# A change to a kernel

A Trainium2 kernel in Tile. Each change is traced through the code before it is run; then its result is given, and at the end why.

## The inputs

From the reference program:

~~~python
D_MODEL = 1024
BATCH = 1
SEQ = 512
DEPTH = 1
GRID_W = 64
CTX_LEN = 256
D_A = D_MODEL
HEAD_A = 64
H_A = D_A // HEAD_A
R_W = 64
R_A = 64
R_G = 128
SHIFT_W = 3
GN_EPS = 64e-5
D_B = D_MODEL
CHUNK = 128
G_B = 8
C_B = D_B // G_B
N_EXP = 16
CAP_FACTOR = 2
D_FF = 2 * D_MODEL
N_RWKV = 3 * D_A + 2 * R_W + 2 * R_A + R_G
N_IN = N_RWKV + 2 * D_B + 2 * D_MODEL
ALPHA = (2 * DEPTH) ** 0.25
BETA = (8 * DEPTH) ** -0.25
LN_EPS = 1e-5
kernel_name = "hybrid_rwkv7_gmlp_ecmoe_diffusion_block"
_first_inputs = setup_inputs
_narrow_inputs = setup_inputs
~~~

The reference program's inputs, by name, type and shape:

~~~text
x: float32 [1, 512, 1024]
c: float32 [1, 1024]
ctx: float32 [1, 256, 1024]
c_ctx: float32 [1024]
ada_w: float32 [1, 1024, 6144]
ada_b: float32 [1, 6144]
w_in: float32 [1, 1024, 7552]
shift_conv: float32 [1, 3, 3456]
w0: float32 [1, 2, 1024]
w2: float32 [1, 2, 64, 1024]
a0: float32 [1, 2, 1024]
a2: float32 [1, 2, 64, 1024]
g2: float32 [1, 128, 1024]
k_k: float32 [1, 1024]
k_a: float32 [1, 1024]
r_k: float32 [1, 16, 64]
lnx_g: float32 [1, 1024]
lnx_b: float32 [1, 1024]
sgu_ln_g: float32 [1, 1024]
sgu_ln_b: float32 [1, 1024]
sgu_w: float32 [1, 8, 128, 128]
sgu_b: float32 [1, 8, 128]
w_branch_a: float32 [1, 1024, 1024]
w_branch_b: float32 [1, 1024, 1024]
w_out: float32 [1, 1024, 1024]
ln1_g: float32 [1, 1024]
ln1_b: float32 [1, 1024]
router_w: float32 [1, 1024, 16]
exp_w1: float32 [1, 16, 1024, 2048]
exp_w3: float32 [1, 16, 1024, 2048]
exp_w2: float32 [1, 16, 2048, 1024]
ln2_g: float32 [1, 1024]
ln2_b: float32 [1, 1024]
~~~

## The kernel

This version passes the check below. Parts that the changes do not touch are left out, as marked.

~~~python
from contextlib import ExitStack
import concourse.bass as bass
import concourse.tile as tile
from concourse import mybir
from concourse._compat import with_exitstack
F32 = mybir.dt.float32
F32R = mybir.dt.float32r
I32 = mybir.dt.int32
AF = mybir.ActivationFunctionType
OP = mybir.AluOpType
AX = mybir.AxisListType
PSUM = bass.MemoryType.PSUM
DRAM = bass.MemoryType.DRAM
D = 1024
KT = 8
TL = 512
TC = 256
TT = TL + TC
C = 64
NCX = TC // C
NCL = TL // C
NC = NCX + NCL
NE = 16
ALPHA = 2.0 ** 0.25
# ... lines 25 to 36 stand in the diff
@with_exitstack
def block_kernel(es: ExitStack, tc, x, ctx, cT, ada_w, ada_b, pc, rows, w_ch, w_vs, w2, a2, g2, sgu_w,
                 wba, wbb, w_out, rw, e1, e3, e2, out):
    nc = tc.nc
    V, S, G, PE, SY = nc.vector, nc.scalar, nc.gpsimd, nc.tensor, nc.sync
    cp = es.enter_context(tc.tile_pool(name="const", bufs=1))
    sm = es.enter_context(tc.tile_pool(name="small", bufs=2))
    keep = es.enter_context(tc.tile_pool(name="keep", bufs=1))
    big_cm = tc.tile_pool(name="big", bufs=1)
    big = big_cm.__enter__()
    pp = es.enter_context(tc.tile_pool(name="ps", bufs=8, space=PSUM))
    dp = es.enter_context(tc.tile_pool(name="dr", bufs=1, space=DRAM))
# ... lines 49 to 53 left out
    def T(shape, name="t", dt=F32):
        return big.tile(shape, dt, name=nm(name), tag="big", bufs=NBIG)
    def K(shape, name="t", dt=F32):
        return keep.tile(shape, dt, name=nm(name), tag="keep", bufs=NKEEP)
    def P(name="p"):
        return pp.tile([128, 512], F32, name=nm(name), tag="ps")
    def mm(o, l, r, start=True, stop=True):
        PE.matmul(o, l, r, start=start, stop=stop, skip_group_check=True)
    def mm3(o, l, r, start, stop):
        mm(o, l[0], r[0], start, False)
        mm(o, l[0], r[1], False, False)
        mm(o, l[1], r[0], False, stop)
    cTt = cp.tile([128, KT, 2], F32, name="cTt")
    SY.dma_start(cTt, cT)
    pcol = cp.tile([128, NPC], F32, name="pcol")
    SY.dma_start(pcol, pc)
    def col(name, i):
        j = PC[name] + i
        return pcol[:, j:j + 1]
    jp = T([128, 128], "jp", I32)
    G.iota(jp, pattern=[[1, 128]], base=0, channel_multiplier=-1)
    ident = cp.tile([128, 128], F32, name="ident")
    V.tensor_scalar(ident, jp, 0.0, None, op0=OP.is_equal)
# ... lines 77 to 82 left out
    for h in (0, 64):
        G.iota(jd[h:h + 64], pattern=[[1, 64]], base=0, channel_multiplier=-1)
        G.iota(js[h:h + 64], pattern=[[1, 64]], base=0, channel_multiplier=1)
# ... lines 86 to 88 left out
    V.tensor_scalar(mS, jd, 0.0, None, op0=OP.is_gt)
    V.tensor_scalar(mF, jd, 0.0, None, op0=OP.is_ge)
    V.tensor_scalar(mR, js, 63.0, None, op0=OP.is_lt)
    rmask = T([128, TT], "rmask")
    G.memset(rmask, 1.0)
    G.memset(rmask[:, ::C], 0.0)
    iotas = cp.tile([128, 64], F32, name="iotas")
    G.iota(iotas, pattern=[[1, 64]], base=1, channel_multiplier=0, allow_small_or_imprecise_dtypes=True)
# ... lines 97 to 99 left out
    V.tensor_scalar(hka, hka, 0.5, None, op0=OP.mult)
    V.tensor_scalar(omka, pcol[:, PC["k_a"]:PC["k_a"] + 8], -1.0, 1.0, op0=OP.mult, op1=OP.add)
# ... lines 102 to 105 left out
    def rstd(v, n, eps, scale=1.0):
# ... lines 107 to 109 left out
        V.tensor_scalar(a, v, scale, eps, op0=OP.mult, op1=OP.add)
        V.tensor_scalar(t.bitcast(I32), a.bitcast(I32), 1, None, op0=OP.logical_shift_right)
# ... lines 112 to 176 left out
    for i in range(6):
        xt = T([128, D], "x")
        SY.dma_start(xt, ctx[i * 128:(i + 1) * 128, :] if i < 2 else x[(i - 2) * 128:(i - 1) * 128, :])
        xts.append(xt)
    def ada_load(n):
        ws = []
        for q in range(4):
            w = T([128, 2, 512], "adaw")
            SY.dma_start(w, ada_w[:, 2 * q:2 * q + 2, n * 512:(n + 1) * 512])
            ws.append(w)
        return ws
    def ada_chunk(ws):
        p = P("ada")
        for k in range(KT):
            g = k % 4
            mm(p[32 * g:32 * g + 32, :], sP[:, k, :], ws[k // 2][:, k % 2, :], start=(k < 4), stop=(k >= 4))
        a = T([128, 512], "adao")
        S.activation(a, p, AF.Copy)
# ... lines 195 to 199 left out
    for i in range(6):
        V.tensor_scalar(xts[i], xts[i], mv6[:, i, 0:1], r6[:, i:i + 1], op0=OP.subtract, op1=OP.mult)
    def ada_cols(n):
        a = ada_chunk(aw.pop(n))
# ... lines 204 to 208 left out
        V.tensor_reduce(dst, p.rearrange("p (b g m) -> p b m g", b=4, g=4)[:, :, 0:2, :], AX.X, OP.add)
        V.tensor_tensor(dst, dst, adab_col[:, which, b0:b0 + 4, None].to_broadcast([128, 4, 2]), OP.add)
        if which == 1:
            V.tensor_scalar(dst, dst, 1.0, None, op0=OP.add)
# ... lines 213 to 222 left out
    plain, zi, late = {}, {}, {"row": [], "wi": 0}
    na = 0
    for t, j in UNITS:
        zi[t, j] = len(wsrc)
        wsrc.append((wbb[j] if t == "b" else w_ch[{"u": 27, "s": 43, "a": 35}[t] + j]).rearrange("p k n -> p (k n)"))
        plain[len(wsrc)] = lambda w, k=na: ada_part(k, w)
        wsrc.append(ada_w[:, na % 8, 2048 + (na // 8) * 1024:3072 + (na // 8) * 1024])
        na += 1
    zw = WStream(wsrc, ahead=2, pre=2, plain=plain)
    zw.load_to(3)
    w2p, a2p = [], []
    for d in range(2):
        for lst, src, nme in ((w2p, w2, "w2p"), (a2p, a2, "a2p")):
            t = T([128, D], nme)
            for h in (0, 64):
                SY.dma_start(t[h:h + 64, :], src[d])
            lst.append(t)
    hL = [[K([128, 2, TL], "hL", F32R) for _ in range(4)] for _ in range(2)]
    hC = [[K([128, 4, TC], "hC", F32R) for _ in range(2)] for _ in range(2)]
    def hl(k):
        return hL[0][k // 2][:, k % 2, :], hL[1][k // 2][:, k % 2, :]
    def hc(k):
        return hC[0][k // 4][:, k % 4, :], hC[1][k // 4][:, k % 4, :]
    def pair_w(lst):
        for d in range(2):
            t = lst[d]
            lst[d] = w = K([128, D], "wp", F32R)
            S.activation(w, t, AF.Copy)
# ... lines 251 to 266 stand in the diff
            ada_cols(k // 4)
            ada_cols(k // 4 + 2)
            if k:
                zw.step()
        for (dst, i0, n, j) in ((hl(k), 2, 4, 0), (hc(k), 0, 2, 1)):
            p = P("ht")
            w = n * 128
            for i in range(n):
                PE.transpose(p[:, i * 128:i * 128 + 128], xts[i0 + i][:, k * 128:k * 128 + 128], ident)
            t = T([128, TL], "hf")
            V.tensor_scalar(t[:, :w], p[:, :w], md[:, 1, k, j:j + 1], md[:, 0, k, j:j + 1], op0=OP.mult, op1=OP.add)
            S.activation(dst[0], t[:, :w], AF.Copy)
            G.tensor_tensor(dst[1], t[:, :w], dst[0].bitcast(F32), OP.subtract)
    def zmm(w, want_ctx):
# ... lines 281 to 283 left out
        for k in range(KT):
            st, sp = k == 0, k == KT - 1
            hh, hlo = hl(k)
            mm(pl, wh[:, k, :], hh, st, False)
            mm(pl, wh[:, k, :], hlo, False, False)
            if want_ctx:
                ch_, cl = hc(k)
                mm(pc_[:, :TC], wh[:, k, :], ch_, st, False)
                mm(pc_[:, :TC], wh[:, k, :], cl, False, False)
                mm(pc_[:, :TC], wl[:, k, :], ch_, False, sp)
            mm(pl, wl[:, k, :], hh, False, sp)
        return pl, pc_
    def shifted(n, want_ctx, name):
        return shift_in(n, zmm(zw.get(n), want_ctx), name)
    def shift_in(n, ps, name):
# ... lines 299 to 301 left out
        o = T([128, TT if want_ctx else TL], name)
        w0c, w1c, w2c = (col("shift", i * 27 + t) for i in range(3))
        parts = [x for x in ((pc_, 0, TC), (pl, TC if want_ctx else 0, TL)) if x[0] is not None]
        for (pz, off, n) in parts:
            S.activation(o[:, off:off + n], pz[:, :n], AF.Identity, scale=w1c)
        for (pz, off, n) in parts:
            V.scalar_tensor_tensor(o[:, off + 1:off + n], pz[:, 0:n - 1], w0c, o[:, off + 1:off + n],
                                   op0=OP.mult, op1=OP.add)
            V.scalar_tensor_tensor(o[:, off:off + n - 1], pz[:, 1:n], w2c, o[:, off:off + n - 1],
                                   op0=OP.mult, op1=OP.add)
# ... lines 312 to 318 left out
    sdg = cp.tile([128, TL], F32, name="sdg")
# ... lines 320 to 324 left out
    Vd = [dp.tile([TT, D], F32, name=f"Vd{d}") for d in range(2)]
    Bd = dp.tile([KT, 128, TL], F32, name="Bd")
    spills = []
    def flush():
        for a, b in spills:
            SY.dma_start(a, b)
# ... lines 331 to 333 left out
    def both(l, r):
        p1, p2 = P("b1"), P("b2")
        mm(p1, l, r[:, TC:TT])
        mm(p2[:, :TC], l, r[:, 0:TC])
        return ((p2[:, :TC], slice(0, TC)), (p1, slice(TC, TT)))
    st_ = {}
    def z_k(ct, part):
        if part == 0:
            st_[ct] = {"ps": zmm(zw.get(3 + 3 * ct), True)}
        else:
            st_[ct]["k"] = shift_in(3 + 3 * ct, st_[ct].pop("ps"), "kt")
    def z_sq(ct):
        s = st_[ct]
        s["sq"] = T([128, TT], "sq")
        S.activation(s["sq"], s["k"], AF.Square, scale=col("k_k", ct))
    def z_v(ct, part=0):
        st_[ct]["v"] = shifted(5 + 3 * ct, True, "vt")
    def z_r(ct):
        st_[ct]["r"] = shifted(4 + 3 * ct, False, "rt")
    def prep_a(ct, d):
        s = st_[ct]
        cs = slice(ct * 128, ct * 128 + 128)
        p2 = P("b2")
# ... lines 357 to 366 stand in the diff
        for o, p, q, bias in s.pop(("ev", d)):
            t = s[o, d] = T([128, TT], o)
            S.activation(t[:, TC:], p, AF.Tanh, scale=0.5, bias=bias)
            S.activation(t[:, :TC], q, AF.Tanh, scale=0.5, bias=bias)
    def rev(ap, d):
        return ap[:, ::-1] if d else ap
    def prep_scan(ct, d):
        s = st_[ct]
        a, sg = s["a", d], s["g", d]
        V.tensor_scalar(sg, sg, 1.0, None, op0=OP.add)
        L = s["L", d] = T([128, TT], "L")
        V.tensor_tensor_scan(L, rmask, rev(sg, d), 0.0, OP.mult, OP.add)
        kd = s["kd", d] = T([128, TT], "kd")
        S.activation(kd, a, AF.Identity, scale=col("k_a", ct), bias=omka[:, ct:ct + 1])
        Ge = s["Ge", d] = T([128, NC, C + 1], "Ge")
        G.memset(Ge[:, :, 0:1], 1.0)
        S.activation(Ge[:, :, 1:], ch(L), AF.Exp, scale=-0.5 * DEC)
        S.activation(L, L, AF.Exp, scale=0.5 * DEC)
        S.activation(gC[:, d, :, ct], Ge[:, :, C], AF.Copy)
# ... lines 386 to 388 left out
    def prep_akk(ct, d):
        s = st_[ct]
        V.scalar_tensor_tensor(s["a", d], s["a", d], 1.0, s["sq"], op0=OP.add, op1=OP.mult)
    def prep_ro(ct, d):
# ... lines 393 to 399 left out
        spills.append((Rd_[d, ct], ro))
    def prep_rk(ct):
        s = st_[ct]
        s["rk"] = T([128, TL], "rk")
        V.scalar_tensor_tensor(s["rk"], s["r"], col("r_k", ct), s["kd", 0][:, TC:], op0=OP.mult, op1=OP.mult)
    def prep_sg(ct, d):
        s = st_[ct]
        kd, sg = s.pop(("kd", d)), s.pop(("g", d))
        V.tensor_mul(sg, s["L", d], rev(kd, d))
        for e in range(2):
            h = slice(e * 64, e * 64 + 64)
            spills.append((Xd_[d, ct, h, :, 1 - e, :], ch(sg)[h]))
    def prep_al(ct, d):
        s = st_[ct]
        kk, Ge = s["sq"], s.pop(("Ge", d))
        al = T([128, NC, C], "al")
        V.tensor_mul(al, Ge[:, :, 0:C], ch(kk) if d == 0 else ch(kk)[:, ::-1, ::-1])
        spills.append((Ad_[d, ct], al))
    def prep_L(ct, d):
        s = st_[ct]
        L, a = s.pop(("L", d)), s.pop(("a", d))
        V.scalar_tensor_tensor(L, L, 0.5, rev(a, d), op0=OP.mult, op1=OP.mult)
        for e in range(2):
            h = slice(e * 64, e * 64 + 64)
            spills.append((Xd_[d, ct, h, :, e, :], ch(L)[h]))
    def prep_k(ct):
# ... lines 426 to 429 left out
        S.activation(rs, rs, AF.Exp, scale=-0.5)
    def prep_kk(ct):
        s = st_[ct]
        V.scalar_tensor_tensor(s["sq"], s["k"], col("k_k", ct), s["sq"], op0=OP.mult, op1=OP.mult)
    def prep_v(ct):
        s = st_[ct]
        cs = slice(ct * 128, ct * 128 + 128)
        for d, src in enumerate((s["v"], s.pop("vr"))):
            vs = T([128, 6, 128], "vs")
            for lo, n in ((0, 4), (4, 2)):
                p = P("vT")
                for i in range(n):
                    t0 = (lo + i) * 128
                    PE.transpose(p[:, i * 128:i * 128 + 128], src[:, t0:t0 + 128], ident)
                S.activation(vs[:, lo:lo + n, :], p[:, :n * 128].rearrange("p (a b) -> p a b", a=n), AF.Copy)
            spills.append((Vd[d][:, cs].rearrange("(a p) n -> p a n", p=128), vs))
    def prep_bonus(ct):
        s = st_[ct]
        pb = P("bon")
        mm(pb, bones, s["rk"])
        bo = T([128, TL], "bo")
        V.tensor_mul(bo, pb, s["v"][:, TC:])
        spills.append((Bd[ct], bo))
    vg = []
    def z_vs(n, i):
        if n == 0:
            vg.append(T([128, D], "vg"))
# ... lines 457 to 461 left out
        S.activation(vg[i][:, n * 512:n * 512 + 512], p, AF.Gelu)
    def prep_vr(ct):
        s = st_[ct]
        s["vr"] = T([128, TT], "vr")
        S.activation(s["vr"].rearrange("p (a b) -> p a b", b=128),
                     s["v"].rearrange("p (a b) -> p a b", b=128)[:, :, ::-1], AF.Copy)
# ... lines 468 to 478 left out
    Mo = dp.tile([4, 128, D], F32, name="Mo")
    ones = cp.tile([128, 128], F32, name="ones")
    G.memset(ones, 1.0)
    def ada_begin(wi):
        a = late["a", wi] = T([128, D], "adacc")
        G.memset(a, 0.0)
        SY.dma_start(a[0:1, :], ada_b[2 * wi:2 * wi + 2, :].rearrange("a n -> (a n)")[None, :])
    def ada_part(k, w):
        wi, k = divmod(k, 8)
        a = late["a", wi]
        V.scalar_tensor_tensor(a, w, sC[:, k:k + 1], a, op0=OP.mult, op1=OP.add)
# ... lines 490 to 496 stand in the diff
            z_k(ct, 0)
            if ct:
                prep_d1(ct - 1)
            else:
                zw.step()
            zw.step()
            z_k(ct, 1)
            if ct:
# ... lines 505 to 512 left out
            zw.step()
# ... lines 514 to 524 left out
            zw.step()
            if ct > KT - 3:
                zw.step()
# ... lines 528 to 530 left out
        st_["ws"] = [zw.get(ZV + q) for q in range(4)]
        zw.eng = G
        z_vs(0, 0)
        zw.step()
# ... lines 535 to 538 left out
        zw.step()
        z_vs(0, 2)
        zw.step()
        z_vs(0, 3)
        ada_begin(0)
        zw.pre = 2
        st_["ws"] = [zw.get(ZV + 4 + q) for q in range(4)]
    for i in range(4):
        z_vs(1, i)
    st_.pop("ws")
# ... lines 549 to 563 left out
    def halves(e):
        return (slice(0, 64), slice(64, 128)) if e == 0 else (slice(64, 128), slice(0, 64))
# ... lines 566 to 583 left out
    def prep(si, d):
# ... lines 585 to 588 left out
        for b in range(2):
            p = P("sc").rearrange("p (c e n) -> p c e n", c=4, e=2)
            for q in range(4):
                ct = 4 * b + q
                mm(p[:, q], xx[:, ct].rearrange("p s n -> p (s n)"), al[:, :, ct, :])
            cc = slice(4 * b, 4 * b + 4)
            for e in range(2):
                own, oth = halves(e)
                S.activation(ap[own, cc, :], p[own, :, e, :], AF.Copy)
            for e in range(2):
                own, oth = halves(e)
                V.tensor_tensor(al[oth, e, cc, :], p[oth, :, e, :],
                                mS[oth, None, :].to_broadcast([64, 4, C]), OP.mult)
    def wave_out(si):
        w, s = divmod(si, 2)
        av = AP_[si].rearrange("p d c i -> p (d c) i")
        for e in range(2):
            for h in range(2):
                r0 = e * 64 + h * 32
                SY.dma_start(Asd[w, h, s, e].rearrange("d c j i -> j (d c) i"), av[r0:r0 + 32, :, h * 32:h * 32 + 32])
    gens, waves = [], []
    def pump(n):
        while n > 0 and gens:
            if next(gens[0][1], None) is None:
                gens.pop(0)
            n -= 1
    def rank1(Dt, X, j):
        m, n = j + 1, 31 - j
        tv = tmpi[:, :m * n].rearrange("p (m i) -> p m i", m=m)
        V.tensor_tensor(tv, Dt[:, j, None, j + 1:].to_broadcast([128, m, n]),
                        X[:, 0:m, j:j + 1].to_broadcast([128, m, n]), OP.mult)
        V.tensor_tensor(X[:, 0:m, j + 1:], X[:, 0:m, j + 1:], tv, OP.subtract)
    def wave(w):
        Dt = T([128, 32, 32], "Dt")
        SY.dma_start(Dt, Asd[w].rearrange("h s e d c j i -> (h s e d c) j i"))
        X = T([128, 32, 32], "Xt")
        G.memset(X, 0.0)
        G.memset(X.rearrange("p a b -> p (a b)")[:, ::33], 1.0)
# ... lines 627 to 630 left out
        gens.append((w, gen()))
        waves.append((w, Dt, X))
    def wave_done():
        w, Dt, X = waves.pop(0)
        V.tensor_copy(Dt[0:64], X[0:64].rearrange("p m i -> p i m"))
        SY.dma_start(Xpd[w].rearrange("s e d c m i -> (s e d c) m i"), Dt[0:64])
        SY.dma_start(Xsd[w].rearrange("h s e d c m i -> (h s e d c) m i"), X)
    st_tp = {}
    def wave_in(si):
        w, s = divmod(si, 2)
        tp, x1 = st_tp["tp", si % 4], st_tp["x1", si % 2]
        TP[si], X1[si] = tp, x1
        tv = tp.rearrange("p d c i -> p (d c) i")
        for e in range(2):
            SY.dma_start(x1[e * 64:e * 64 + 32, e].rearrange("p d c i -> p (d c) i"),
                         Xpd[w, s, e].rearrange("d c m i -> m (d c) i"))
        for e in range(2):
            for h in range(2):
                r0 = e * 64 + h * 32
                SY.dma_start(tv[r0:r0 + 32, :, h * 32:h * 32 + 32], Xsd[w, h, s, e].rearrange("d c m i -> m (d c) i"))
    def static_pair(b):
        for i in (2 * b, 2 * b + 1):
            st_tp["tp", i] = K([128, 2, KT, C], "tp")
            V.memset(st_tp["tp", i], 0.0)
            if b == 0:
                st_tp["x1", i] = K([128, 2, 2, KT, 32], "x1")
                G.memset(st_tp["x1", i], 0.0)
    def statics(_):
        for d in range(2):
            st_tp["zn", d] = K([128, 2, KT, C], "zn")
            G.memset(st_tp["zn", d], 0.0)
        st_tp["o1"] = K([128, 2, 2, KT, 32], "o1")
        S.activation(st_tp["o1"].rearrange("p a b c i -> p (a b c i)"), zcol.to_broadcast([128, D]), AF.Copy)
    def statics_ro():
        for b in range(2):
            for d in range(2):
                ro = st_tp["ro", d, b] = K([128, 2, KT, C], "ro")
                for e in range(2):
                    G.memset(ro[halves(e)[1], e], 0.0)
    def row(i, mk=None):
        t = (mk or T)([128, D], "row")
        SY.dma_start(t, rows[i:i + 1, :].to_broadcast([128, D]))
        return t
# ... lines 674 to 680 stand in the diff
            p = P("adr")
            mm(p, ones, a[:, hs])
            S.activation(m[:, hs], p, AF.Identity, bias=1.0 if wi == 2 else 0.0)
        spills.append((Mo[wi], m))
    def level(si):
        ap, x1, o1 = AP_.pop(si), X1.pop(si), st_tp["o1"]
        for d in range(2):
            p = P("l1")
            pv = p[:, :256].rearrange("p (c n) -> p c n", n=32)
            for ct in range(KT):
                for e in range(2):
                    r0 = e * 64 + 32
                    mm(pv[r0:r0 + 32, ct], ap[:, d, ct, 32:64], x1[:, e, d, ct, :])
            for e in range(2):
                r0 = e * 64 + 32
                S.activation(o1[r0:r0 + 32, e, d], pv[r0:r0 + 32], AF.Copy, scale=-1.0)
    def level2(si):
        tp, o1 = TP[si], st_tp["o1"]
        for d in range(2):
            p = P("l2")
            pv = p[:, :256].rearrange("p (c n) -> p c n", n=32)
            for ct in range(KT):
                for e in range(2):
                    mm(pv[e * 64:e * 64 + 32, ct], o1[:, e, d, ct, :], tp[:, d, ct, 32:64])
            for e in range(2):
                r0 = e * 64
                S.activation(tp[r0:r0 + 32, d, :, 32:64], pv[r0:r0 + 32], AF.Copy)
    def vload(dst, si, d):
        lat, c = cidx(si, d)
        t0 = (TC if lat else 0) + (c ^ d) * C
        src = Vd[d][t0:t0 + C, :].rearrange("t (c e n) -> t c e n", c=KT, e=2)
        SY.dma_start(dst[64:128, 0], src[:, :, 0, :])
        SY.dma_start(dst[0:64, 1], src[:, :, 1, :])
# ... lines 714 to 722 left out
    def ro_load(si):
        for d in range(2):
            lat, c = cidx(si, d)
            if lat:
                ro = RO[si, d] = st_tp["ro", d, si % 2]
                for e in range(2):
                    own, oth = halves(e)
                    SY.dma_start(ro[own, e], Rd_[d, :, own, c, :].rearrange("c p n -> p c n"))
    def keys_t(si):
        for d in range(2):
            bk = BK[si, d] = T([128, KT, 2, C], "bk")
            xx = XX[si, d]
            for b in range(2):
# ... lines 736 to 738 left out
                S.activation(bk[:, 4 * b:4 * b + 4], p.rearrange("p (c e n) -> p c e n", c=4, e=2), AF.Copy)
    yt = [None] * 4
    QS = {}
    def zed(si, d):
        al, sv, zn = AL.pop((si, d)), SV[si, d], st_tp["zn", d]
        zp = P("zp").rearrange("p (c n) -> p c n", c=KT)
        for ct in range(KT):
            for e in range(2):
                mm(zp[halves(e)[0], ct], al[:, e, ct, :], sv[:, e, ct, :])
        S.activation(zn[0:64, 0], zp[0:64], AF.Copy, scale=-1.0)
        S.activation(zn[64:128, 1], zp[64:128], AF.Copy, scale=-1.0)
    def you(si, d):
        tp, uv, zn = TP[si][:, d], UV[si, d], st_tp["zn", d]
        up = P("up").rearrange("p (c n) -> p c n", c=KT)
        for ct in range(KT):
            for e in range(2):
                mm(up[halves(e)[0], ct], tp[:, ct, :], zn[:, e, ct, :])
        S.activation(uv[0:64, 0], up[0:64], AF.Copy)
        S.activation(uv[64:128, 1], up[64:128], AF.Copy)
    def state(si, d):
        bk, sv, uv, svn = BK.pop((si, d)), SV[si, d], UV[si, d], SV[si + 1, d]
        u = uidx(si, d)
        sp = P("sp").rearrange("p (c n) -> p c n", c=KT)
        for ct in range(KT):
            for e in range(2):
                mm(sp[halves(e)[0], ct], bk[:, ct, e, :], uv[:, e, ct, :])
        for e in range(2):
            own, _ = halves(e)
            V.tensor_tensor(svn[own, e], sp[own], sv[own, e], OP.add)
            V.tensor_tensor(svn[own, e], svn[own, e], gC[own, d, u, :, None].to_broadcast([64, KT, C]), OP.mult)
    def query(si, d):
        xx, ro = XX.pop((si, d)), RO[si, d]
        qs = QS[si, d] = T([128, 2, KT, C], "qs")
        mq = mR if d else mF
        for b in range(2):
            p = P("qs").rearrange("p (c e n) -> p e c n", c=4, e=2)
            for q in range(4):
                ct = 4 * b + q
                mm(p[:, :, q], xx[:, ct].rearrange("p s n -> p (s n)"), ro[:, :, ct, :])
            for e in range(2):
                V.tensor_tensor(qs[:, e, 4 * b:4 * b + 4, :], p[:, e], mq[:, None, :].to_broadcast([128, 4, C]), OP.mult)
    def why(si):
        got = []
        for d in range(2):
            lat, c = cidx(si, d)
            tt = c // 2
            if yt[tt] is None:
                yt[tt] = K([128, D], "y")
            got.append((RO.pop((si, d)), QS.pop((si, d)), SV.pop((si, d)), UV.pop((si, d)), yt[tt],
                        slice((c % 2) * 64, (c % 2) * 64 + 64), (c < NCL // 2) == (d == 0)))
        for b in range(2):
            ps = [P("yp") for _ in range(2)]
            for q in range(4):
                ct = 4 * b + q
                for e in range(2):
                    cs = slice(q * 128 + e * 64, q * 128 + e * 64 + 64)
                    for p, (ro, qs, sv, uv, _, hs, _) in zip(ps, got):
                        mm(p[hs, cs], ro[:, e, ct, :], sv[:, e, ct, :], start=True, stop=False)
                    for p, (ro, qs, sv, uv, _, hs, _) in zip(ps, got):
                        mm(p[hs, cs], qs[:, e, ct, :], uv[:, e, ct, :], start=False, stop=True)
            for p, (ro, qs, sv, uv, y, hs, first) in zip(ps, got):
                dst = y[hs, b * 512:b * 512 + 512]
                if first:
# ... lines 802 to 811 stand in the diff
        ug[g] = T([128, TL], "u")
        S.activation(ug[g], pl, AF.Gelu)
    def u_s(g):
        p = P("sgu")
# ... lines 816 to 823 stand in the diff
            ysH.append(K([128, 2, TL], "ysH", F32R))
            ysL.append(K([128, 2, TL], "ysL", F32R))
        H, L = ysH[g // 2][:, g % 2, :], ysL[g // 2][:, g % 2, :]
        S.activation(H, u, AF.Copy)
        V.tensor_tensor(L, u, H.bitcast(F32), OP.subtract)
    def gate_s(j):
        pl, _ = zmm(zw.get(zi["s", j]), False)
        gg_[j] = T([128, TL], "gs")
        S.activation(gg_[j], pl, AF.Sigmoid)
    def mul(gs, p, j):
        V.tensor_mul(gs, gs, p)
        spills.append((Md[j], gs))
    def gate_b(j):
        wh, wl = (t.rearrange("p (k n) -> p k n", k=KT) for t in zw.get(zi["b", j]))
# ... lines 838 to 840 left out
        late_mul.append((gg_.pop(j), p, j))
    def gate_a(j):
        pl, _ = zmm(zw.get(zi["a", j]), False)
        ga = T([128, TL], "ga")
        S.activation(ga, pl, AF.Sigmoid)
        spills.append((Gd[j], ga))
    def prep_one(s):
        for d in range(2):
            prep(s, d)
            if s in DROP:
                XX.pop((s, d))
# ... lines 852 to 891 left out
    run = {"u": u_z, "s": gate_s, "b": gate_b, "a": gate_a}
    zw.pre = 2
    zw.ahead = 3
    zw.eng = V
    with tc.manual_schedule():
        hook("u", -1)
        mv4 = cp.tile([128, 4, 2], F32, name="mv4")
        for i in range(4):
            ln_stats(vg[i], mv4[:, i, :])
# ... lines 901 to 914 stand in the diff
                while lag:
                    u_s(lag.pop(0))
            hook(t, j)
            while len(late_mul) > (t == "b"):
# ... lines 919 to 927 stand in the diff
        for e in range(2):
            V.memset(SV[0, d][halves(e)[0], e], 0.0)
    PLAN = (
        "K0 V0 a4.0 r a4.1 o4 t S1 z0.0 X0 R4 z0.1 y0.0 y0.1 s0.0 s0.1 p8 a5.0 a5.1 z1.1 o5 v2 U1 V1 K1 X1 p2 "
        "i2 i3 S2 z1.0 y1.0 y1.1 s1.0 s1.1 U2 V2 p8 K2 X2 S3 z2.0 z2.1 y2.0 y2.1 s2.0 s2.1 p8 U3 V3 K3 X3 S4 "
        "z3.0 z3.1 p8 l6 F2 y3.0 y3.1 D2 i4 s3.0 s3.1 a6.0 l7 a6.1 o6 i5 U4 V4 K4 X4 S5 z4.0 z4.1 q4.0 q4.1 "
        "a7.0 a7.1 o7 v3 R5 y4.0 s4.0 y4.1 s4.1 p8 w4 p4 U5 V5 K5 X5 p4 S6 z5.0 z5.1 p4 q5.0 q5.1 p8 l8 F3 R6 "
        "y5.0 y5.1 D3 i6 i7 s5.0 a8.0 a8.1 s5.1 o8 w5 l9 U6 V6 K6 X6 S7 z6.1 q6.0 q6.1 z6.0 a9.0 a9.1 o9 v4 "
        "R7 y6.0 y6.1 s6.0 s6.1 p8 w6 p4 U7 V7 K7 X7 p4 S8 z7.0 z7.1 p4 q7.0 q7.1 p8 l10 F4 R8 y7.0 y7.1 D4 "
        "i8 i9 s7.0 s7.1 a10.0 a10.1 o10 w7 l11 U8 V8 K8 X8 S9 z8.0 z8.1 q8.0 q8.1 a11.0 a11.1 o11 v5 R9 y8.0 "
        "y8.1 s8.0 s8.1 p8 w8 p4 U9 V9 K9 X9 p2 S10 z9.0 z9.1 q9.1 p4 q9.0 p8 F5 R10 y9.0 y9.1 D5 i10 i11 "
# ... lines 939 to 947 left out
    OPS = {
        "z": zed, "q": query, "y": you, "s": state, "w": why, "a": prep, "p": pump, "l": prep_load, "o": wave_out,
        "v": wave, "F": finish_wave, "D": lambda w: wave_done(), "i": wave_in, "R": ro_load, "U": uv_load, "S": sv_load,
        "V": level, "K": keys_t, "X": level2, "t": static_pair, "r": statics_ro,
# ... lines 952 to 963 left out
    def gnorm(half):
# ... lines 965 to 967 left out
        for o in range(2):
            V.tensor_reduce(mu[:, o], yv[o], AX.X, OP.add)
        V.tensor_scalar(mu, mu, 1.0 / 64, None, op0=OP.mult)
        yield 1
        for o in range(2):
            V.tensor_tensor(yv[o], yv[o], mu[:, o, :, None].to_broadcast([128, 16, 64]), OP.subtract)
            sq = T([128, 16, 64], "gsq")
            G.tensor_tensor(sq, yv[o], yv[o], OP.mult)
            yield 1
            V.tensor_reduce(vr[:, o], sq, AX.X, OP.add)
        rg = rstd(vr.rearrange("p a b -> p (a b)"), 32, GN_EPS, 1.0 / 64).rearrange("p (a b) -> p a b", a=2)
        for o in range(2):
            G.tensor_tensor(yv[o], yv[o], rg[:, o, :, None].to_broadcast([128, 16, 64]), OP.mult)
    def readout_load(half):
        bo = []
        for i in HALF[half]:
            t = T([128, KT, 128], "bo")
            SY.dma_start(t, Bd[:, :, i * 128:i * 128 + 128].rearrange("c p n -> p c n"))
            G.tensor_tensor(t, t, pcol[:, PC["lnx_b"]:PC["lnx_b"] + 8][:, :, None].to_broadcast([128, KT, 128]), OP.add)
            bo.append(t)
        gb = []
        for src in (Gd, Md):
            for b in range(2):
                t = T([128, 4, 256], "gb")
                for o, i in enumerate(HALF[half]):
                    SY.dma_start(t[:, :, o * 128:o * 128 + 128],
                                 src[4 * b:4 * b + 4, :, i * 128:i * 128 + 128].rearrange("c p n -> p c n"))
                gb.append(t)
        GB[half] = bo, gb
    def readout(half):
        H = [K([128, 4, 256], "yAH", F32R) for _ in range(2)]
# ... lines 999 to 1022 left out
    def branch_a(half, side=None):
# ... lines 1024 to 1029 left out
        for n, j in enumerate(range(KT) if half == 0 else JORD):
# ... lines 1031 to 1047 left out
            S.activation(hd, t, AF.Copy)
            if tail:
                V.tensor_tensor(*tail)
            tail = (mL[j // 4][:, j % 4, :], t, hd.bitcast(F32), OP.subtract)
# ... lines 1052 to 1060 left out
    R = st_tp
    def out_mm(half, outs, mg, last=False):
        ps = {(o, n): P("yx") for o in outs for n in range(2)}
        def term(q, k, w, ns):
            for o in outs:
                l = tuple(m[k // 4][:, k % 4, o * 128:o * 128 + 128] for m in mg)
                for n in ns:
                    cs = slice(n * 512, n * 512 + 512)
                    mm3(ps[o, n], l, (w[0][:, cs], w[1][:, cs]), q == 0, q == KT - 1)
# ... lines 1070 to 1085 left out
    HS = (slice(0, 512), slice(512, 1024))
    def out_ln(half, outs, ps):
        tiles = [HALF[half][o] for o in outs]
        n = len(tiles)
        mv = sm.tile([128, n, 2], F32, name=nm("mv"), tag=f"mv{n}")
        for q, (o, i) in enumerate(zip(outs, tiles)):
            t = acc[i] = K([128, D], "x1")
            st = sm.tile([128, 2, 6], F32, name=nm("st"), tag="st")
            for h, hs in enumerate(HS):
                V.tensor_mul(t[:, hs], ps[o, h], R["gt1"][:, hs])
                V.scalar_tensor_tensor(t[:, hs], R["x", i][:, hs], ALPHA, t[:, hs], op0=OP.mult, op1=OP.add)
                V.bn_stats(st[:, h, :], t[:, hs])
# ... lines 1098 to 1100 left out
        for q, i in enumerate(tiles):
            for hs in HS:
                t = acc[i][:, hs]
                V.scalar_tensor_tensor(t, t, mv[:, q, 0:1], R["l1g"][:, hs], op0=OP.subtract, op1=OP.mult)
                V.scalar_tensor_tensor(t, t, r[:, q:q + 1], R["l1b"][:, hs], op0=OP.mult, op1=OP.add)
        yield
        mv = cp.tile([128, n, 2], F32, name=nm("mw"))
        for q, i in enumerate(tiles):
            ln_stats(acc[i], mv[:, q])
        r = rstd(mv[:, :, 1], n, LN_EPS)
        rk = cp.tile([128, n], F32, name=nm("rk"))
        V.tensor_copy(rk, r)
        for q, i in enumerate(tiles):
            ST2[i] = mv[:, q], rk[:, q:q + 1]
        yield
        for q, i in enumerate(tiles):
# ... lines 1117 to 1124 stand in the diff
        w = R["rw2"] = K([128, 2, KT, NE], "rw2")
        for i in range(2):
            V.tensor_tensor(w[:, i], R["rw"], cols[:, i, :, None].to_broadcast([128, KT, NE]), OP.mult)
    def router_prep():
        w = R["rw2"]
        p = P("rc")
        for k in range(KT):
            mm(p[:, :2 * NE].rearrange("p (i e) -> p i e", i=2), ones, w[:, :, k, :], k == 0, k == KT - 1)
        R["rc"] = cp.tile([128, 2 * NE], F32, name="rc")
        S.activation(R["rc"], p[:, :2 * NE], AF.Copy)
    def router_a(i):
        h = acc[i]
        hT = HT[i] = T([128, KT, 128], "h2T")
        for b in range(2):
# ... lines 1139 to 1141 left out
            S.activation(hT[:, 4 * b:4 * b + 4, :], p.rearrange("p (a b) -> p a b", a=4), AF.Copy)
    def router_l(i):
        p, hT = P("lg"), HT.pop(i)
        LG[i] = p
        for k in range(KT):
            mm(p[:, :NE], hT[:, k, :], R["rw2"][:, 1, k, :], start=(k == 0), stop=(k == KT - 1))
    def router_b(i):
        p = LG.pop(i)
        mv, r = ST2.pop(i)
        a = aff[:, i, :]
        V.scalar_tensor_tensor(a, R["rc"][:, NE:], mv[:, 0:1], p[:, :NE], op0=OP.mult, op1=OP.subtract)
        V.scalar_tensor_tensor(a, a, r, R["rc"][:, :NE], op0=OP.mult, op1=OP.subtract)
# ... lines 1154 to 1156 left out
        S.activation(a, a, AF.Exp, scale=-1.0, bias=mx, accum_out=sme)
        V.reciprocal(sme, sme)
        V.tensor_scalar(a, a, sme, None, op0=OP.mult)
# ... lines 1160 to 1162 left out
    def srow(src, mk=None):
        t = (mk or T)([128, D], "srow")
        SY.dma_start(t, src)
        return t
# ... lines 1167 to 1172 left out
    aws = WStream(wa_src + wo_src + [wa_src[j] for j in JORD[len(JRES):]] + [wo_src[k] for k in KORD[len(KRES):]],
                  ahead=2, pre=4, eng=lambda n: (V, G)[n % 2] if n < 14 else G)
    gn = [gnorm(0), gnorm(1)]
    def early(si, at):
        if si == nst - 2:
            if at == 0:
                st_tp["g2"] = T([128, D], "g2")
                SY.dma_start(st_tp["g2"], g2)
# ... lines 1181 to 1190 left out
                readout(0)
    with tc.manual_schedule():
        run_plan(PLAN)
    run_plan(PLAN_END, early)
    S.activation(zcol2[:, 1:2], zcol, AF.Exp)
    readout_load(1)
    R["s2c"] = cp.tile([128, 2, KT], F32, name="s2c")
    for i in range(2):
        SY.dma_start(R["s2c"][:, i, :], Mo[1 + i, 0, :].rearrange("(k p) -> p k", p=128))
# ... lines 1200 to 1207 stand in the diff
    def side_a():
        for n, _ in enumerate(gn[1]):
            if n == 1:
                router_cols()
            yield
    sa = side_a()
    branch_a(0, sa)
    drain(sa)
    router_prep()
    readout(1)
    for i in HALF[0]:
        R["x", i] = srow(x[i * 128:(i + 1) * 128, :])
    ps = out_mm(0, (0, 1), MG.pop(0))
# ... lines 1221 to 1223 left out
    for i in HALF[1]:
        R["x", i] = srow(x[i * 128:(i + 1) * 128, :])
    mg = MG.pop(1)
    next(side), next(side)
    ps = out_mm(1, (0,), mg)
    sid1 = out_ln(1, (0,), ps)
    next(sid1), next(sid1)
    ps = out_mm(1, (1,), mg, True)
# ... lines 1232 to 1251 left out
    for i in range(4):
        S.activation(acc[i], acc[i], AF.Copy, scale=ALPHA)
    S.activation(zcol2[:, 1:2], zcol, AF.Silu)
    wks = K([NE, 2, TL], "wk")
    wk, slot = wks[:, 0], wks[:, 1]
    m8 = cp.tile([NE, 8], F32, name="m8")
    for r in range(8):
        src = wk if r else affT
        V.max(m8, src)
        V.match_replace(wk, m8, src, -1.0)
    V.tensor_scalar(wk, wk, 0.0, None, op0=OP.is_lt)
    V.tensor_tensor_scan(slot, on16, wk, 0.0, OP.mult, OP.add)
# ... lines 1264 to 1269 left out
    gt2 = srow(Mo[3], K)
    big_cm.__exit__(None, None, None)
    wpool = es.enter_context(tc.tile_pool(name="wide", bufs=1, reuse_waits="tile"))
    ohs, xes, ohT, gv, yes, hidTs = {}, {}, {}, {}, {}, {}
    def wload(shape, *srcs):
        t = wpool.tile(shape, F32, name=nm("we"), tag="wide", bufs=NBIG // 2)
        for d, src in srcs:
            SY.dma_start(d(t) if d else t, src)
        return t
    def one_hot(e0):
        o = ohs[e0] = K([128, 4, 128], "oh")
        for i in range(4):
            V.tensor_tensor(o[:, i].rearrange("p (e s) -> p e s", e=2), iotas[:, None, :].to_broadcast([128, 2, 64]),
                            sl[:, i, e0:e0 + 2, None].to_broadcast([128, 2, 64]), OP.is_equal)
        xes[e0] = K([128, KT, 128], "xe")
    def gather(e0, k0, k1):
        p = P("xe")
        for k in range(k0, k1):
# ... lines 1288 to 1294 stand in the diff
        p = P("ohT")
        for i in range(4):
            PE.transpose(p[:, i * 128:i * 128 + 128], oh[:, i], ident)
        S.activation(t, p, AF.Copy)
        g = gv[e0] = sm.tile([128, 1], F32, name=nm("gate"), tag="gate")
        p = P("gate")
        for i in range(4):
            mm(p[:, :2], oh[:, i], aff[:, i, e0:e0 + 2], start=(i == 0), stop=(i == 3))
        for j in range(2):
            V.tensor_copy(g[j * 64:j * 64 + 64], p[j * 64:j * 64 + 64, j:j + 1])
    AHEAD = {0: [(2, 4)], 1: [(4, 6)], 2: [(6, 8)]}
    def hidden(e):
        j = e % 2
        X = xes[e - j][:, :, j * 64:j * 64 + 64]
        pn = [P("hh") for _ in range(4)]
        for k in range(KT):
            ks = slice(k * 128, k * 128 + 128)
            wa = wload([128, 2048], (None, e1[e, ks, :]))
            wb = wload([128, 2048], (None, e3[e, ks, :]))
            for n in range(4):
                ns = slice(n * 512, n * 512 + 512)
                mm(pn[n][0:64], X[:, k, :], wa[:, ns], start=(k == 0), stop=(k == KT - 1))
                mm(pn[n][64:128], X[:, k, :], wb[:, ns], start=(k == 0), stop=(k == KT - 1))
# ... lines 1318 to 1320 left out
        if j:
            xes.pop(e - 1)
        hds = [K([64, 2, 512], "hd") for _ in range(2)]
# ... lines 1324 to 1328 left out
    def hidden_t(e, hds):
        hT = hidTs[e] = K([128, 16, 64], "hidT")
        for b, hd in enumerate(hds):
# ... lines 1332 to 1336 left out
            S.activation(hT[:, b * 8:b * 8 + 8, :], p.rearrange("p (a b) -> p a b", a=8), AF.Copy)
    def merge(e, p, cs, same=False):
        j = e % 2
        rs = slice(j * 64, j * 64 + 64)
        y = yes[e - j][rs, cs]
        if not same:
            S.activation(y, p, AF.Copy)
        V.scalar_tensor_tensor(y, p if same else y, gv[e - j][rs], gt2[rs, cs], op0=OP.mult, op1=OP.mult)
    def spread(e0, cs, st=None):
        for i in range(4):
            p = P("co")[:, :cs.stop - cs.start]
            mm(p, ohT[e0][:, i * 128:i * 128 + 128], yes[e0][:, cs])
            V.tensor_add(acc[i][:, cs], acc[i][:, cs], p)
            if st is not None:
                V.bn_stats(fst[:, i, st, :], acc[i][:, cs])
    def back(e):
        if e % 2 == 0:
            yes[e] = K([128, D], "ye")
        hidT = hidTs.pop(e)
        py = P("ye")
        for c in range(8):
            wc = wload([128, 2, 1024], (None, e2[e, c * 256:c * 256 + 256, :].rearrange("(p j) n -> p j n", j=2)))
            for j in range(2):
                f = 2 * c + j
                for n in range(2):
                    mm(py[n * 64:n * 64 + 64], hidT[:, f, :], wc[:, j, HS[n]], start=(f == 0), stop=(f == 15))
# ... lines 1363 to 1367 left out
    for e in range(NE):
# ... lines 1369 to 1371 left out
        if e:
            back(e - 1)
        if e % 2 == 0:
            route_back(e)
        elif e + 1 < NE:
            gather(e + 1, 0, 4)
            gather(e + 1, 4, KT)
        hidden_t(e, hds)
        if e % 2 == 0 and e:
# ... lines 1381 to 1387 stand in the diff
    hn = cn // 2
    for c in range(4):
        cs = slice(c0, c0 + cn)
        py = P("ye")
        for b in range(2):
            wc = wload([128, 4, 2, cn], *[
                ((lambda t, q=q: t[:, q]), e2[e, (4 * b + q) * 256:(4 * b + q) * 256 + 256, cs].rearrange("(p j) n -> p j n", j=2))
                for q in range(4)])
            for q in range(8):
                for n in range(2):
                    mm(py[n * 64:n * 64 + 64, :hn], hidT[:, 8 * b + q, :], wc[:, q // 2, q % 2, n * hn:n * hn + hn],
                       start=(b == 0 and q == 0), stop=(b == 1 and q == 7))
        for n in range(2):
            merge(e, py[n * 64:n * 64 + 64, :hn], slice(c0 + n * hn, c0 + n * hn + hn), n == 1)
        if c:
            spread(e - 1, prev, c - 1)
        prev = cs
        c0 += cn
    spread(e - 1, prev, 3)
    with tc.manual_schedule():
# ... lines 1408 to 1412 left out
        for i in (1, 3):
            S.activation(acc[i], acc[i], AF.Identity, bias=nmu[:, i:i + 1])
            G.tensor_tensor(acc[i], acc[i], l2[0], OP.mult)
        V.scalar_tensor_tensor(acc[0], acc[0], mv[:, 0, 0:1], l2[0], op0=OP.subtract, op1=OP.mult)
        r = rstd(mv[:, :, 1], 4, LN_EPS)
        for i in (0, 2, 1, 3):
            if i == 2:
                V.scalar_tensor_tensor(acc[i], acc[i], mv[:, i, 0:1], l2[0], op0=OP.subtract, op1=OP.mult)
            V.scalar_tensor_tensor(acc[i], acc[i], r[:, i:i + 1], l2[1], op0=OP.mult, op1=OP.add)
            SY.dma_start(out[i * 128:i * 128 + 128, :], acc[i])
def _layout(i):
    import numpy as np
    g = {k: np.asarray(v) for k, v in i.items()}
    def pcols(a):
        return np.ascontiguousarray(a).reshape(-1, 128).T
    def blocks(w):
        k, n = w.shape
        return np.ascontiguousarray(w.reshape(k // 128, 128, n // 128, 128).transpose(2, 1, 0, 3))
    w_in = g["w_in"][0]
    nr = 3456
    w_ch = np.concatenate([w_in[:, :nr + 1024], w_in[:, nr + 2048:]], axis=1)
    w_vs = w_in[:, nr + 1024:nr + 2048]
    ada_w = g["ada_w"][0]
    ada_b = g["ada_b"][0]
    sw = g["shift_conv"][0]
# ... lines 1438 to 1444 stand in the diff
        "cT": np.stack([g["c"][0].reshape(128, 8), g["c_ctx"].reshape(128, 8)], axis=-1),
# ... lines 1446 to 1453 stand in the diff
        "a2": g["a2"][0],
        "g2": g["g2"][0],
        "sgu_w": g["sgu_w"][0].transpose(2, 0, 1),
        "wba": blocks(g["w_branch_a"][0]),
        "wbb": blocks(g["w_branch_b"][0]),
        "w_out": g["w_out"][0],
        "rw": g["router_w"][0].reshape(8, 128, 16).transpose(1, 0, 2),
        "e1": g["exp_w1"][0],
# ... lines 1462 to 1464 left out
def kernel(**inputs):
    import numpy as np
# ... lines 1467 to 1470 left out
    for name, a in _layout(inputs).items():
        a = np.ascontiguousarray(a)
        arrays[f"in_{name}"] = a
        args.append(nc.dram_tensor(f"in_{name}", a.shape, mybir.dt.from_np(a.dtype), kind="ExternalInput").ap())
# ... lines 1475 to 1478 left out
    return r.results[0]["out_0_dram"].reshape(1, 512, 1024)
~~~

## The check

Each version is built for the chip and then run in the instruction-level simulator with its race detector on. The run must end, and the outputs must be finite and agree with the reference within bounds. A version can fail by a data race, a semaphore race, a deadlock, NaN or inf, wrong values, a read of memory that it has not written, or a refusal by the build. The simulator fills memory that was never written with NaN and refuses most reads of bytes that still belong to an earlier tile. Tile gives a tile its slot at its first write; tiles of one tag take their slots in the order in which the code first writes them, while other ready work may be reordered; a deadlock over slots is found when the kernel is built. The race detector takes semaphore waits and drains, with what follows from them, as order. Queue order serves between TensorE's matmuls and transposes, except in the row-tile case below; on another engine it does not order a compute instruction's write after an earlier compute instruction's read, whatever the distance. It also counts as data races, when nothing orders them, two engines on one PSUM bank and 32-partition quadrant, reads included; two matmuls from different row tiles of one tiling mode into one bank and quadrant; and two Pool instructions in which different Q7 cores both read or both write the same 16 partitions, the cores being counted from each operand's start partition. A wait on an engine's compute instruction covers its earlier compute instructions. Most reads of SBUF or PSUM bytes last written under another tensor's name are refused, padding included.

## Change 1, to the kernel above

~~~diff
--- before.py
+++ after.py
@@ -25,12 +25,12 @@
 LN_EPS = 1e-5
 GN_EPS = 64e-5
 DEC = float(__import__("math").exp(-0.5))
-NKEEP = 17
-NBIG = 32
+NKEEP = 16
+NBIG = 33
 PC = {}
 _n = 0
 for _k, _w in (("w0", 16), ("a0", 16), ("k_k", 8), ("k_a", 8), ("lnx_g", 8), ("lnx_b", 8), ("r_k", 8),
-               ("shift", 81), ("ada_b", 16), ("ln1_g", 8), ("ln1_b", 8)):
+               ("shift", 81), ("ada_b", 16), ("ln1_g", 8), ("ln1_b", 8), ("sg_g", 8), ("sg_b", 8)):
     PC[_k] = _n
     _n += _w
 NPC = _n
@@ -251,16 +251,17 @@
             h = slice(64 - 64 * d, 128 - 64 * d)
             V.tensor_tensor(w[h], t[h], w[h].bitcast(F32), OP.subtract)
     def pair_x(t):
+        A, B = (T([128, 2, TL], n, F32R) for n in ("xp", "xl"))
+        Cc = T([128, 4, TC], "xc", F32R)
         hs = []
         for d in range(2):
             h, o = slice(64 * d, 64 * d + 64), slice(64 - 64 * d, 128 - 64 * d)
-            x2 = T([128, TT], "xp", F32R)
-            S.activation(x2[h], t[h], AF.Copy)
-            SY.dma_start(x2[o].bitcast(F32), x2[h].bitcast(F32))
-            lo = T([128, TT], "xl", F32R)
-            G.memset(lo[o].bitcast(F32), 0.0)
-            V.tensor_tensor(lo[h], t[h], x2[h].bitcast(F32), OP.subtract)
-            hs.append((x2, lo))
+            for x2, lo, ts in ((A[:, d], B[:, d], slice(TC, TT)), (Cc[:, d], Cc[:, 2 + d], slice(0, TC))):
+                S.activation(x2[h], t[h, ts], AF.Copy)
+                SY.dma_start(x2[o].bitcast(F32), x2[h].bitcast(F32))
+                G.memset(lo[o].bitcast(F32), 0.0)
+                V.tensor_tensor(lo[h], t[h, ts], x2[h].bitcast(F32), OP.subtract)
+            hs.append(((A[:, d], B[:, d]), (Cc[:, d], Cc[:, 2 + d])))
         return hs
     for k in range(KT):
         if k % 4 == 0:
@@ -357,10 +358,10 @@
         ev = s["ev", d] = []
         for o, lst, src, bias, off in (("g", w2p, dwt, "w0", TC), ("a", a2p, dat, "a0", 0)):
             p = P("b1")
-            w, (xh, xl) = lst[d][:, cs], src[d]
-            for o_, t_ in ((p, slice(TC, TT)), (p2[:, off:off + TC], slice(0, TC))):
-                mm(o_, w, xh[:, t_], True, False)
-                mm(o_, w, xl[:, t_], False, True)
+            w = lst[d][:, cs]
+            for o_, (xh, xl) in zip((p, p2[:, off:off + TC]), src[d]):
+                mm(o_, w, xh, True, False)
+                mm(o_, w, xl, False, True)
             ev.append((o, p, p2[:, off:off + TC], col(bias, d * 8 + ct)))
     def prep_tanh(ct, d):
         s = st_[ct]
@@ -490,7 +491,7 @@
         if k == 4 and wi < 3:
             ada_begin(wi + 1)
         if k == 7:
-            late["row"].append(a)
+            late["row"].append((zw.ns, a))
     zw.pre = -1
     with tc.manual_schedule():
         for ct in range(KT):
@@ -674,7 +675,7 @@
     Md = dp.tile([KT, 128, TL], F32, name="Md")
     Gd = dp.tile([KT, 128, TL], F32, name="Gd")
     def ada_row(wi):
-        a = late["row"].pop(0)
+        a = late["row"].pop(0)[1]
         m = T([128, D], "mod")
         for h in range(2):
             hs = slice(h * 512, h * 512 + 512)
@@ -802,10 +803,19 @@
                     S.activation(dst, p[hs], AF.Copy)
                 else:
                     V.tensor_tensor(dst, dst, p[hs], OP.add)
-    sg_g, sg_b, sb_r = row(0), row(1), row(2)
+    sb_r = row(0)
     swt = T([128, 8, 128], "swt")
     SY.dma_start(swt, sgu_w)
+    sbt = T([128, 8, 128], "sbt")
     ug, gg_, late_mul = {}, {}, []
+    def sgu_bias():
+        for h in range(2):
+            p = P("cs")
+            mm(p, ones, swt[:, 4 * h:4 * h + 4, :])
+            for q in range(4):
+                g = 4 * h + q
+                V.scalar_tensor_tensor(sbt[:, g, :], p[:, q * 128:q * 128 + 128], col("sg_b", g),
+                                       sb_r[:, g * 128:g * 128 + 128], op0=OP.mult, op1=OP.add)
     ysH, ysL = [], []
     def u_z(g):
         pl, _ = zmm(zw.get(zi["u", g]), False)
@@ -816,8 +826,8 @@
         for i in range(4):
             mm(p[:, i * 128:i * 128 + 128], vg[i][:, g * 128:g * 128 + 128], swt[:, g, :])
         t = T([128, 4, 128], "sgt")
-        V.tensor_tensor(t, p.rearrange("p (a b) -> p a b", a=4),
-                        sb_r[:, None, g * 128:g * 128 + 128].to_broadcast([128, 4, 128]), OP.add)
+        V.scalar_tensor_tensor(t, p.rearrange("p (a b) -> p a b", a=4), col("sg_g", g),
+                               sbt[:, g, None, :].to_broadcast([128, 4, 128]), op0=OP.mult, op1=OP.add)
         u = ug.pop(g)
         V.tensor_mul(u, t.rearrange("p a b -> p (a b)"), u)
         if g % 2 == 0:
@@ -901,14 +911,14 @@
         r4 = rstd(mv4[:, :, 1], 4, LN_EPS)
         for i in range(4):
             V.tensor_scalar(vg[i], vg[i], mv4[:, i, 0:1], r4[:, i:i + 1], op0=OP.subtract, op1=OP.mult)
-            V.tensor_mul(vg[i], vg[i], sg_g)
-            V.tensor_add(vg[i], vg[i], sg_b)
         lag = []
         for t, j in UNITS:
             zw.eng = V
             run[t](j)
             if t == "u":
                 lag.append(j)
+                if j == 0:
+                    sgu_bias()
             if lag and (len(lag) > 2 or t != "u"):
                 u_s(lag.pop(0))
             if t == "s" and j == 0:
@@ -919,9 +929,11 @@
                 mul(*late_mul.pop(0))
             if t in "sa":
                 flush()
-            if late["row"]:
+            if late["row"] and late["row"][0][0] < zw.ns - 3:
                 ada_row(late["wi"])
                 late["wi"] += 1
+        if late["row"]:
+            ada_row(late["wi"])
         hook("end", 0)
     flush()
     for d in range(2):
@@ -1117,8 +1129,6 @@
             t, h = acc[i], K([128, D], "h2")
             h2t[i] = h
             ln_apply(h, t, mv[:, q], rk[:, q:q + 1])
-            G.tensor_tensor(h, h, R["sc2"], OP.mult)
-            G.tensor_tensor(h, h, R["sh2"], OP.add)
             yield
     def router_cols():
         cols = R["s2c"]
@@ -1200,8 +1210,7 @@
     R["rw"] = K([128, KT, NE], "rw")
     SY.dma_start(R["rw"], rw)
     R["gt1"] = srow(Mo[0], K)
-    R["l1g"], R["l1b"] = row(3, K), row(4, K)
-    R["sh2"], R["sc2"] = srow(Mo[1], K), srow(Mo[2], K)
+    R["l1g"], R["l1b"] = row(1, K), row(2, K)
     affon = K([NE, 2, TL], "affT")
     affT, on16 = affon[:, 0], affon[:, 1]
     G.memset(on16, 1.0)
@@ -1288,7 +1297,9 @@
             for i in range(4):
                 mm(p[:, (k - k0) * 128:(k - k0) * 128 + 128], h2t[i][:, k * 128:k * 128 + 128], ohs[e0][:, i],
                    start=(i == 0), stop=(i == 3))
-        S.activation(xes[e0][:, k0:k1, :], p[:, :(k1 - k0) * 128].rearrange("p (a b) -> p a b", b=128), AF.Copy)
+        for k in range(k0, k1):
+            S.activation(xes[e0][:, k, :], p[:, (k - k0) * 128:(k - k0) * 128 + 128], AF.Identity,
+                         scale=R["s2c"][:, 1, k:k + 1], bias=R["s2c"][:, 0, k:k + 1])
     def route_back(e0):
         oh = ohs.pop(e0)
         t = ohT[e0] = K([128, TL], "ohT")
@@ -1381,7 +1392,7 @@
             for n in range(2):
                 spread(e - 2, HS[n])
             ohT.pop(e - 2), yes.pop(e - 2), gv.pop(e - 2)
-    l2 = row(5, K), row(6, K)
+    l2 = row(3, K), row(4, K)
     fst = K([128, 4, 4, 6], "fst")
     e, hidT = NE - 1, hidTs.pop(NE - 1)
     c0, cn, prev = 0, 256, None
@@ -1438,7 +1449,7 @@
     pc = np.concatenate([
         pcols(g["w0"][0]), pcols(g["a0"][0]), pcols(g["k_k"][0]), pcols(g["k_a"][0]), pcols(g["lnx_g"][0]),
         pcols(g["lnx_b"][0]), pcols(g["r_k"][0]), pcols(sw), pcols(ada_b[:2048]),
-        pcols(g["ln1_g"][0]), pcols(g["ln1_b"][0])], axis=1)
+        pcols(g["ln1_g"][0]), pcols(g["ln1_b"][0]), pcols(g["sgu_ln_g"][0]), pcols(g["sgu_ln_b"][0])], axis=1)
     return {
         "x": g["x"][0],
         "ctx": g["ctx"][0],
@@ -1446,8 +1457,7 @@
         "ada_w": ada_w.reshape(128, 8, 6144),
         "ada_b": ada_b[2048:].reshape(8, 512),
         "pc": pc,
-        "rows": np.stack([g["sgu_ln_g"][0], g["sgu_ln_b"][0], g["sgu_b"][0].reshape(-1), g["ln1_g"][0],
-                          g["ln1_b"][0], g["ln2_g"][0], g["ln2_b"][0]]),
+        "rows": np.stack([g["sgu_b"][0].reshape(-1), g["ln1_g"][0], g["ln1_b"][0], g["ln2_g"][0], g["ln2_b"][0]]),
         "w_ch": blocks(w_ch),
         "w_vs": w_vs.reshape(8, 128, 2, 512).transpose(2, 1, 0, 3),
         "w2": g["w2"][0],
~~~

### Trace

1. The hunks in order.
 - `NKEEP` goes 17 to 16 and `NBIG` 32 to 33; `pcol` gains 16 columns.
 - `pair_x` packs its results into tiles `xp`, `xl` (each [128,2,512]) and `xc` ([128,4,256]), tag "big".
 - The matmul loop before `prep_tanh` reads those pairs.
 - `late["row"]` holds tuples, and `ada_row` takes element 1.
 - `sg_g`/`sg_b` row tiles go; `sbt` and `sgu_bias` come (two PSUM tiles, tag "ps").
 - `u_s` uses `scalar_tensor_tensor`; two `vg` ops per tile go.
 - The `ada_row` call is delayed, with one call after the loop.
 - `h2` loses two Pool ops; keep tiles `sh2`, `sc2` go.
 - `gather` evacuates with scale and bias columns of `R["s2c"]`.
 - Row indices and the host's `rows` and `pc` change.

2. SBUF space: keep loses 4 KiB per partition, big gains 4 KiB, and `pcol` gains 16 x 4 = 64 bytes. `wide` has `NBIG // 2` = 16 buffers either way, at most 8 KiB each, 128 KiB inside the 132 KiB that big gives back. The net growth is 64 bytes.

3. Keep slots, early phase. Is 16 enough for `hL`, `hC` and `wp`? `hL` is 2 x 4 = 8 tiles of 4 KiB, `hC` is 2 x 2 = 4, and `pair_w` makes 2 per list, 4 over the two lists. The sum is 16, so this phase just fits.

4. Keep slots, the `ys` phase. `ysH` and `ysL` are made at g = 0, 2, 4, 6, so 8 tiles, beside 8 `hL` tiles still read by the gates: 16. What the left-out hook lines place here is not visible, so nothing is concluded from this phase.

5. Keep slots, the scan. The printed builders give:
 - `static_pair(0)`: `tp` 0 and 1, `x1` 0 and 1, 4 tiles.
 - `static_pair(1)`: `tp` 2 and 3, 2 tiles.
 - `statics`: `zn` twice and `o1`, 3 tiles.
 - `statics_ro`: `ro` for 2 x 2 pairs, 4 tiles.
 That makes 13. `why` adds `yt[tt] = K([128, D], "y")` for tt 0 to 3, 4 more: 17 in all. The old constant is exactly 17. Each has tag "keep", so shape does not matter.

6. Are all 17 alive together? `first` is `(c < NCL // 2) == (d == 0)`, so direction 0 meets low chunks first and direction 1 high ones. With si = 4 being the first latent step, w4 takes c = 0 and 7, so tt 0 and 3; w5 takes c = 1 and 6, the same two tiles; w6 takes c = 2 and 5, so tt 1 and 2. After w4 there are 15 tiles, and in w6 the first new `y` is the 16th and the second is the 17th.

7. Could one of the 13 be released before w6's second `y` is first written? `wave_in` takes `st_tp["tp", si % 4]` and `st_tp["x1", si % 2]`; the plan has `i8 i9` and `i10 i11` after `w6`, so all four `tp` (steps 8 to 11) and both `x1` are written and read later. `o1` is written in `level` and read in `level2`, and `X8` follows w6. `zn` is written by `zed`, and `z8.0 z8.1` follow. `ro` for both parities is reloaded by `R8` and `R9`, after w6. `y` tiles 0 and 3 get the other direction's chunks later. No release is possible, since a tile is released only after all its accessors.

8. What does the wait do? The 17th tile's first write is `S.activation(dst, p[hs], AF.Copy)` inside `why(6)`, under `tc.manual_schedule()`. It waits for a slot whose holder is last used by work later in the same order, for instance ScalarE's own `S.activation(o1[...])` of `V7` onward, queued behind it. Under `tc.manual_schedule()` ScalarE's order is fixed, so later ACT work cannot pass. The slot needs the later work, and the later work needs the slot. The cycle is closed when the kernel is built.

9. `pair_x`: for d = 0, `h` is 0:64 and `o` is 64:128; `x2[h]` is written by ACT, `x2[o]` by DMA, `lo[o]` by memset, `lo[h]` by VectorE. Thus `A[:, d]`, `B[:, d]`, `Cc[:, d]` and `Cc[:, 2 + d]` are whole on 128 partitions for both d. The consumer zips (p with `A`/`B`, 512 columns) and (p2 slice with `Cc`, 256 columns), which agree.

10. SGU: the old value is sum over s of (v·g + b)·w plus sb. The new one is g·sum(v·w) plus b·sum(w) plus sb, with channel on partitions and `ones` giving the column sum. `sgu_bias` runs at j = 0, while the first `u_s` needs `len(lag) > 2` or a non-u unit, so `sbt` is written earlier. Each STT has one PSUM tensor input, which is legal.

11. Rows: the host stacks sgu_b, ln1_g, ln1_b, ln2_g, ln2_b, and the reads use 0; 1, 2; 3, 4. `pc` appends sg_g, sg_b in the `PC` order.

12. `gather`: `R["s2c"]` holds `Mo[1]` in row 0 (bias) and `Mo[2]`, with 1 added, in row 1 (scale). Feature k·128+p lies on partition p, matching `xes`. An empty slot would get the bias, but its gate would be zero from `oh`.

13. Delayed `ada_row`: tuples are consumed with `[1]` and the test reads `[0][0]`. Whether at most one entry is left after the loop rests on `UNITS` and `WStream`, whose lines are left out.

14. Weighing: the arithmetic of the rewritten pieces agrees. The keep pool has 16 slots against 17 tiles simultaneously live at `w6`, on a fixed schedule with no earlier release. This is met at the build, before any value could be compared, so a slot deadlock is forecast.

Verdict before the run: it deadlocks (chance of passing: 5 in 100).

### Result

The version deadlocked.

~~~text
DeadlockException: Deadlock detected!
Tile y1084_7397 (needed by I-7433, InstActivation from kernel.py::803) is waiting for a slot of tag 'keep' of pool 'keep' (bufs=16); all of that tag's slots are held by o1858_5000, ro870_5094, ro871_5097, ro872_5100, ro873_5103, tp831_4848, tp833_4852, tp876_5128, tp877_5130, x1832_4850, x1834_4854, y1001_6526, y1002_6527, y1083_7396, zn856_4996, zn857_4998.
Tile bk1098_7542 (needed by I-7543, InstMatmult from kernel.py::739) is waiting for a slot of tag 'ps' of pool 'ps' (bufs=8); all of that tag's slots are held by bk1094_7523, bk1095_7529, bk1097_7536, l11091_7484, l11092_7503, yp1086_7399, yp1087_7434, yp1088_7435.
If the tiles on a line above must be live at the same time, raise bufs= for their tag or give some of them another tag.
  line 1486, in kernel: with tile.TileContext(nc) as tc:
~~~

## Trying a fix

Steps 5 to 8 found it: `y1084` at line 803 is step 6's seventeenth tile, and the sixteen holders, `y1083` included, fill `NKEEP = 16`. The `ps` line looks like fallout. One `y` of `why(6)` can take the extra slot of `NBIG = 33`.

~~~diff
--- before.py
+++ after.py
@@ -785,5 +785,5 @@
             tt = c // 2
             if yt[tt] is None:
-                yt[tt] = K([128, D], "y")
+                yt[tt] = (T if tt == 1 else K)([128, D], "y")
             got.append((RO.pop((si, d)), QS.pop((si, d)), SV.pop((si, d)), UV.pop((si, d)), yt[tt],
                         slice((c % 2) * 64, (c % 2) * 64 + 64), (c < NCL // 2) == (d == 0)))
~~~

Keep then peaks at 16 in the scan. The printed change adds no big tile from `w6` on, so 33 slots should cover the old demand plus one `y`. Both tags use 4 KiB slots, so space is unchanged, and earlier phases already passed allocation. Later, keep has lost `sh2` and `sc2`. The risks are left-out keep tiles around `readout(0)` and a fault in the delayed `ada_row` or the new arithmetic that the deadlock hid. Chance of passing: 77 in 100.

The patched version passed the check.

The run confirms that one `y` in tag "big" leaves 16 keep tiles for 16 slots, and that the delayed `ada_row` and the new arithmetic pass in the simulator; the patched version was not run on a chip. The patch cures the fault and gives up only the slot added by `NBIG = 33`, while `y` 1 lives. No hunk was tested alone.

## Why change 1 failed

The rule is that tiles of one tag that are live together each need a slot, and under a fixed order no last use that is later on the same engine, or that depends on such work, can be moved ahead of the write that waits. It rests on the message, which offers to raise `bufs=` or to give some tiles another tag. Before the change, `NKEEP = 17` matched the 17 tiles exactly.

On a chip. The build stops while the instructions are being ordered, so no program exists and nothing reaches a chip.

The trace in hindsight. Steps 5 to 8 decided it, and they hold. The chunk numbers of step 6 rest on `cidx`, which is left out, and step 3 relies on calls of `pair_w` that are left out. Step 13 was left open for lack of `UNITS` and `WStream`; the patched version passed with that code unchanged, and with the pieces of steps 9 to 12.

To carry over. When a change lowers the `bufs` of a shared tag, count every tile of that tag live at the fullest point, above all under a fixed schedule, including tiles allocated late such as `y`, and check that each tile meant to move to another pool has really moved.
